# A change to a kernel

A Trainium2 kernel in raw Bass. Each change is traced through the code before it is run; then its result is given, and at the end why.

## The inputs

From the reference program:

~~~python
D_MODEL = 1024
BATCH = 1
SEQ = 256
DEPTH = 2
N_MIXERS = 2
N_ATTN_LAYERS = (DEPTH + 1) // 2
N_HGRN_LAYERS = DEPTH // 2
ATT_HEADS = 16
ATT_HEAD_DIM = 64
ATT_KV_HEADS = 2
Q_LORA_RANK = 256
IDX_HEADS = 8
IDX_DIM = 128
INDEX_TOPK = 256
Q_BLOCK = 128
ATT_KV_DIM = ATT_KV_HEADS * ATT_HEAD_DIM
ATT_IN_DIM = Q_LORA_RANK + 2 * ATT_KV_DIM + IDX_DIM + IDX_HEADS
HGRN_EXPAND = 128
HGRN_HEADS = D_MODEL // HGRN_EXPAND
HGRN_F_DIM = HGRN_HEADS * HGRN_EXPAND
HGRN_V_DIM = D_MODEL // HGRN_HEADS
HGRN_CHUNK = 64
HGRN_IN_DIM = 2 * HGRN_F_DIM + D_MODEL + D_MODEL
D_FF = -(-8 * D_MODEL // (3 * 256)) * 256
ROPE_THETA = 500000.0
ATT_ROT_DIM = ATT_HEAD_DIM // 4
IDX_ROT_DIM = IDX_DIM // 4
DEEPNORM_ALPHA = (2 * DEPTH) ** 0.25
DEEPNORM_BETA = (8 * DEPTH) ** -0.25
LN_EPS = 1e-5
RMS_EPS = 1e-6
DEPTH_2 = 1
N_HEADS = 16
HEAD_DIM = D_MODEL // N_HEADS
D_FF_2 = ((8 * D_MODEL // 3 + 255) // 256) * 256
CONV_WIDTH = 3
MOBA_BLOCK = 256
MOBA_TOPK = 3
MOBA_QCHUNK = 32
def setup_inputs(seed=0):
    out = dict(first_inputs(seed))
    for name, value in second_inputs(seed + 1).items():
        if name != "x":
            out[name + "_2"] = value
    return out
def setup_inputs(seed=0):
    import zlib
    import numpy as np
    out = dict(_drawn_inputs(seed))
    spreads = {}
    factors = {'att_g_cq': 8.0,
     'att_g_ik': 8.0,
     'att_b_ik': 8.0,
     'hgrn_lb_logits': 4.135,
     'hgrn_g_norm': 8.0,
     'attn_norm_2': 7.371,
     'ffn_norm_2': 3.898,
     'conv_b_2': 3.909,
     'final_norm_2': 2.871}
    for name, (base, spread) in spreads.items():
        noise = np.random.default_rng([zlib.crc32(name.encode()), seed]).standard_normal(out[name].shape)
        drawn = base * np.exp(spread * noise) if base else spread * noise
        out[name] = __import__('jax').numpy.asarray(drawn.astype(out[name].dtype))
    for name, factor in factors.items():
        out[name] = (out[name] * factor).astype(out[name].dtype)
    return out
~~~

## The kernel

This version passes the check below. Parts that the changes do not touch are left out, as marked.

~~~python
from contextlib import ExitStack
import numpy as np
import concourse.bass as bass
from concourse import mybir
F32 = mybir.dt.float32
F32R = mybir.dt.float32r
I32 = mybir.dt.int32
U8 = mybir.dt.uint8
ALU = mybir.AluOpType
ACT = mybir.ActivationFunctionType
AXX = mybir.AxisListType.X
P = 128
# ... lines 13 to 16 left out
HALF = D // 2
RING = 3
UNIT = 2048
# ... lines 20 to 27 left out
NFF = FF // FC
ALPHA = 4 ** 0.25
LN_EPS, RMS_EPS = 1e-5, 1e-6
HH, DH = 8, 128
# ... lines 32 to 54 left out
def weight_units(w):
# ... lines 56 to 58 left out
    def down(m, tiles):
        v = m.rearrange("(t p) n -> p t n", p=P)
        return [[(0, 2, D, v[:, 2 * j:2 * j + 2, :])] for j in range(tiles // 2)]
# ... lines 62 to 74 left out
N_A, N_H, N_M, N_F = 9, 20, 16, 3 * NFF
U_IN, U_IQ, U_UQ, U_AO = 0, 3, 4, 5
U_F0 = N_A
# ... lines 78 to 91 left out
def build(nc, w, out):
    ctx = ExitStack()
    with ctx:
# ... lines 95 to 97 left out
        def S(name):
            if name not in sems:
                sems[name] = ctx.enter_context(nc.semaphore(name))
            return sems[name]
        raw = sb("raw", [P, RING, UNIT])
        whi = sb("whi", [P, RING, UNIT], F32R)
        wlo = sb("wlo", [P, RING, UNIT], F32R)
# ... lines 105 to 217 left out
        units = {}
        for base, lst in ((U_IN, a_units), (U_H, h_units), (U_M, m_units)):
            for j, x in enumerate(lst):
                units[base + j] = x
# ... lines 222 to 239 left out
        def quarter(q):
            return slice(q * UNIT // 4, (q + 1) * UNIT // 4)
        def rope(eng, link, x, heads, half, c0):
            n_ = heads * half
            cos = trig[:, :, 0, c0:c0 + half].unsqueeze(2).broadcast_to([P, RT, heads, half])
            sin = trig[:, :, 1, c0:c0 + half].unsqueeze(2).broadcast_to([P, RT, heads, half])
            x1, x2 = x[:, :, :, 0:half], x[:, :, :, half:2 * half]
            r = [t[:, :, 0:n_].rearrange("p r (g c) -> p r g c", g=heads) for t in (rt1, rt2, rt3, rt4)]
            eng.tensor_tensor(r[0], x1, cos, ALU.mult)
            eng.tensor_tensor(r[1], x2, sin, ALU.mult)
            eng.tensor_tensor(r[2], x2, cos, ALU.mult)
            link(eng.tensor_tensor(r[3], x1, sin, ALU.mult))
            eng.tensor_tensor(x1, r[0], r[1], ALU.subtract)
            return eng.tensor_tensor(x2, r[2], r[3], ALU.add)
        def out_gates(eng, link, r):
            g = sg[:, r, :]
            link(eng.tensor_tensor(g, g, flat(bT)[:, r * D:(r + 1) * D], ALU.mult))
            gv = g.rearrange("p (g c) -> p g c", c=DH)
            return eng.tensor_tensor(gv, gv, gno.unsqueeze(1).broadcast_to([P, HH, DH]), ALU.mult)
        @block.sync
        def _(sp):
            def slot_free(u):
                if u >= RING:
                    sp.wait_ge(S("w_lo"), u - RING + 1)
            def load(u):
                slot_free(u)
                for o, t, c, view in units[u]:
                    dst = raw[:, u % RING, o:o + t * c].rearrange("p (t c) -> p t c", t=t)
                    sp.dma_start(dst, view).then_inc(S(f"w_loaded{u % RING}"), 16)
            def load_up(slot, i, j, gate, val):
                dst = raw[:, slot, :].rearrange("p (t s c) -> p t s c", t=4, s=2)
                for s, m in enumerate((gate, val)):
                    v = m.rearrange("(t p) n -> p t n", p=P)[:, 4 * j:4 * j + 4, bass.ds(i * FC, FC)]
                    sp.dma_start(dst[:, :, s, :], v).then_inc(S(f"w_loaded{slot}"), 16)
            def load_down(slot, i, down):
                dst = raw[:, slot, :].rearrange("p (t c) -> p t c", t=2)
                v = down.rearrange("(g t p) n -> p g t n", p=P, t=2)[:, bass.ds(i, 1), :, :]
                sp.dma_start(dst, v.rearrange("p g t n -> p (g t) n")).then_inc(S(f"w_loaded{slot}"), 16)
            def ffn(U, gate, val, down):
                for j in range(2):
                    slot_free(U + j)
                    load_up((U + j) % RING, 0, j, gate, val)
                with sp.Fori(1, NFF) as i:
                    for j in range(2):
                        sp.wait_ge(S("w_lo"), i * 3 + (U - 3 + j))
                        load_up((U + 2 + j) % RING, i, j, gate, val)
                    sp.wait_ge(S("w_lo"), i * 3 + (U - 1))
                    load_down((U + 4) % RING, i - 1, down)
                slot_free(U + N_F - 1)
# ... lines 289 to 300 stand in the diff
                load(u)
            ffn(U_F1, *w["ffn1"])
            for u in range(U_M, U_M + N_M):
                load(u)
            ffn(U_F2, *w["ffn2"])
            ov = out.rearrange("(r p) n -> p r n", p=P)
            for r in range(RT):
                sp.wait_ge(S("norm"), 4 * 5 + 2 * (r + 1))
                sp.dma_start(ov[:, r, :], h[:, r, :]).then_inc(S("stored"), 16)
            sp.wait_ge(S("stored"), 16 * RT)
        @block.gpsimd
        def _(pool):
            link = Chain(pool, S("pool_chain"))
            for r in range(RT):
                pool.dma_start(posi[:, r:r + 1].bitcast(I32),
                               w["positions"][r * P:(r + 1) * P].rearrange("(p o) -> p o", o=1)).then_inc(S("pos"), 16)
            pool.dma_start(inv, bc(w["inv"], P)).then_inc(S("pos"), 16)
# ... lines 318 to 323 stand in the diff
            pool.dma_start(relrow[0:HQ, :], w["rel_bias_2"]).then_inc(S("cst_loaded"), 16)
            pool.dma_start(cw4[0:44, 0:3, :], w["conv_w_2"].rearrange("j (c p) -> c j p", p=P))\
                .then_inc(S("cst_loaded"), 16)
            pool.dma_start(cw4[0:44, 3, :], w["conv_b_2"].rearrange("(c p) -> c p", p=P))\
                .then_inc(S("cst_loaded"), 16)
            link(pool.memset(mhalf[:, :], -0.5))
            def load_gb(k):
                name, a, b = GB[k]
                if k:
                    pool.wait_ge(S("norm"), 4 * k)
                if name == "ln_g":
                    pool.dma_start(gvec[:, :], bc(w["ln_g"][a, b], P)).then_inc(S("gb"), 16)
                    pool.dma_start(bvec[:, :], bc(w["ln_b"][a, b], P)).then_inc(S("gb"), 16)
                else:
                    pool.dma_start(gvec[:, :], bc(w[name], P)).then_inc(S("gb"), 16)
            def power(k):
                pool.wait_ge(S("ve"), k + 1)
                a, m = VE[k]
                pool.tensor_tensor(rstd[:, a:a + m], ve[:, a:a + m], mhalf[:, a:a + m], ALU.pow)\
                    .then_inc(S("rstd"), 1)
            def lo_part(u, part):
                s_ = u % RING
                if part == 0:
                    pool.wait_ge(S("w_lo"), u)
                    pool.wait_ge(S("w_hi"), u + 1)
                for q in (2 * part, 2 * part + 1):
                    ins = pool.tensor_tensor(wlo[:, s_, quarter(q)], raw[:, s_, quarter(q)],
# ... lines 351 to 359 stand in the diff
            pool.wait_ge(S("iacc"), 2 * HI)
            for c in (0, 256):
                last = pool.affine_select(out=score[:, c:c + P], in_=score[:, c:c + P], compare_op=ALU.is_ge,
                                          fill=CAUSAL_FILL, base=0, pattern=[[-1, P]], channel_multiplier=1)
            last.then_inc(S("score_causal"), 1)
            pool.wait_ge(S("trig"), 1)
            for f in range(2):
                pool.wait_ge(S("q_a"), f + 1)
                q_half = qr[:, :, f * HALF:(f + 1) * HALF].rearrange("p r (g c) -> p r g c", g=HQ // 2)
                rope(pool, link, q_half, HQ // 2, ROT, 0).then_inc(S("q_r"), 1)
                pool.wait_ge(S("q_r"), f + 1)
            pool.wait_ge(S("mask"), 1)
            for c in (0, 256):
                last = pool.affine_select(out=mask[:, c:c + P], in_=mask[:, c:c + P], compare_op=ALU.is_ge,
                                          fill=-NEG, base=0, pattern=[[-1, P]], channel_multiplier=1)
            last.then_inc(S("mask_causal"), 1)
            for r in range(RT):
                lo_part(U_F0 + 1, r)
                power(C_LN[0][r])
            load_gb(1)
            for r in range(RT):
                lo_part(U_H + 1, r)
                power(C_LN[1][r])
            pool.dma_start(lb, bc(w["hgrn_lb_logits"][0], P)).then_inc(S("lb_loaded"), 16)
            pool.dma_start(lb1, bc(w["hgrn_lb_logits"][1], P)).then_inc(S("lb_loaded"), 16)
            pool.dma_start(gno, bc(w["hgrn_g_norm"], P)).then_inc(S("lb_loaded"), 16)
            load_gb(2)
            pool.wait_ge(S("lb_loaded"), 48)
            pool.tensor_tensor(lb1, lb, lb1, ALU.subtract).then_inc(S("lb_diff"), 1)
            hf = dl2.rearrange("p a b -> p (a b)")[:, 0:P]
            for n_, m in enumerate((CHUNK,) + LEVELS):
                nb = P // (2 * m)
                link(pool.memset(hf, 0.0))
                link(pool.memset(hf.rearrange("p (b s m) -> p b s m", s=2, m=m)[:, :, 1, :], 1.0))
                v3 = hf.rearrange("p (b q) -> p b q", q=2 * m)
                link(pool.affine_select(out=v3, in_=v3, compare_op=ALU.is_ge, fill=0.0, base=0,
                                        pattern=[[-2 * m, nb], [0, 2 * m]], channel_multiplier=1))
                link(pool.affine_select(out=v3, in_=v3, compare_op=ALU.is_ge, fill=0.0, base=m - 1,
                                        pattern=[[2 * m, nb], [0, 2 * m]], channel_multiplier=-1))
                link(pool.tensor_copy(maskt[:, n_, :], hf))
            link(pool.tensor_copy(maskt[:, 7, :], ident[:, :]))
            link(pool.memset(ucum, 1.0))
            link(pool.affine_select(out=ucum, in_=ucum, compare_op=ALU.is_ge, fill=0.0, base=0,
                                    pattern=[[1, P]], channel_multiplier=-1))
            u3 = ucum[:, CHUNK:P]
            link(pool.affine_select(out=u3, in_=u3, compare_op=ALU.is_ge, fill=0.0, base=-CHUNK,
# ... lines 406 to 409 left out
            def exponents(l):
# ... lines 411 to 416 left out
                pool.tensor_tensor(dv[:, :, 0, :], mid, bv[:, :, 0, :], ALU.subtract).then_inc(S("lv_d"), 1)
                if l == 0:
                    pool.tensor_copy(dv[:, :, 1, :], bv[:, :, 1, :]).then_inc(S("lv_d"), 1)
                else:
                    pool.tensor_tensor(dv[:, :, 1, :], bv[:, :, 1, :], mid, ALU.subtract).then_inc(S("lv_d"), 1)
# ... lines 422 to 429 left out
            link(pool.tensor_tensor(dc[:, :, 0, :], end(0), bvc[:, :, 0, :], ALU.subtract))
            pool.tensor_tensor(dc[:, :, 0, :], dc[:, :, 0, :], end(1), ALU.add).then_inc(S("lv_d"), 1)
            pool.tensor_tensor(dc[:, :, 1, :], end(1), bvc[:, :, 1, :], ALU.subtract).then_inc(S("lv_d"), 1)
# ... lines 433 to 445 left out
            load_gb(3)
# ... lines 447 to 456 left out
            load_gb(4)
# ... lines 458 to 460 left out
            load_gb(5)
# ... lines 462 to 470 left out
        landed = []
        for u in range(U_ALL + RING):
# ... lines 473 to 475 left out
            landed.append(total[u % RING])
        def unit_len(u):
            return 8 * (IN_COLS - 512) if u == 2 else UNIT
        def hi(u, i=0):
            if u >= U_ALL:
                return
            s = u % RING
            step = landed[u + RING] - landed[u]
            nc.scalar.wait_ge(S(f"w_loaded{s}"), i * step + landed[u])
            if u >= RING:
                nc.scalar.wait_ge(S("w_used"), i * 3 + (u - RING + 1))
            n_ = unit_len(u)
            nc.scalar.activation(whi[:, s, 0:n_], raw[:, s, 0:n_], ACT.Copy).then_inc(S("w_hi"), 1)
        def lo(u, i=0):
            if u >= U_ALL:
                return
            s = u % RING
            n_ = unit_len(u)
            nc.vector.wait_ge(S("w_hi"), i * 3 + (u + 1))
            nc.vector.tensor_tensor(wlo[:, s, 0:n_], raw[:, s, 0:n_], whi[:, s, 0:n_].bitcast(F32),
                                    ALU.subtract).then_inc(S("w_lo"), 1)
        def hi_quarter(u, q):
            s = u % RING
            if q == 0:
                nc.scalar.wait_ge(S(f"w_loaded{s}"), landed[u])
                nc.scalar.wait_ge(S("w_used"), u - RING + 1)
            ins = nc.scalar.activation(whi[:, s, quarter(q)], raw[:, s, quarter(q)], ACT.Copy)
            if q == 3:
                ins.then_inc(S("w_hi"), 1)
        def lo_quarter(u, q):
            s = u % RING
            nc.vector.wait_ge(S("w_hi"), u + 1)
            ins = nc.vector.tensor_tensor(wlo[:, s, quarter(q)], raw[:, s, quarter(q)],
                                          whi[:, s, quarter(q)].bitcast(F32), ALU.subtract)
            if q == 3:
                ins.then_inc(S("w_lo"), 1)
        @block.scalar
        def _(act):
            ac = nc.scalar
# ... lines 515 to 519 left out
            def x_hi(name, k=4):
                for g in range(k):
                    e = ev[name] + g
                    turned(e)
                    ac.activation(flat(xhi[:, 2 * g:2 * g + 2, :]), TB[:, e % 2, :], ACT.Copy)\
                      .then_inc(S("x_hi"), 1)
            def x_hi_rows(name, r):
                for g in range(2):
                    e = ev[name] + 2 * r + g
                    turned(e)
                    ac.activation(xhi[:, 4 * g:4 * g + 4, r * P:(r + 1) * P],
                                  TB[:, e % 2, :].rearrange("p (k c) -> p k c", k=4), ACT.Copy)\
                      .then_inc(S("x_hi"), 1)
            squared = [0]
            def row_squares(r, ready):
                for f in range(2):
# ... lines 536 to 538 left out
                    squared[0] += 1
                    ac.activation(squares[:, f, :], h[:, r, f * HALF:(f + 1) * HALF], ACT.Square,
                                  accum_out=ve[:, 8 + 2 * r + f:9 + 2 * r + f]).then_inc(S("h_sq"), 1)
            def copy_turned(name, dst):
                for g in range(4):
                    e = ev[name] + g
                    turned(e)
                    ac.activation(flat(dst[:, 2 * g:2 * g + 2, :]), TB[:, e % 2, :], ACT.Copy)\
                      .then_inc(S("t_free"), 1)
            def attention(tag, between={}):
                for hd in range(HQ):
                    if hd in between:
                        hi_quarter(*between[hd])
                    act.wait_ge(S("amin" + tag), 2 * hd + 2)
                    for r, (a, b) in enumerate(((0, 128), (128, 384))):
                        ac.activation(pr[:, hd % 3, a:b], pr[:, hd % 3, a:b], ACT.Exp, scale=-1.0,
                                      bias=amin[:, hd, r:r + 1], accum_out=asum[:, hd, r:r + 1])\
                          .then_inc(S("prob" + tag), 1)
            def ffn(k, U, name):
                T0 = ev[name]
                def f_hi(i):
                    for f in range(2):
                        act.wait_ge(S("t_full"), i * 2 + (T0 + f + 1))
                        dst = xhi if isinstance(i, int) and i == NFF - 1 else fhi
                        ac.activation(dst[:, f, :], TB[:, (T0 + f) % 2, 0:T], ACT.Copy).then_inc(S("x_hi"), 1)
                def gates(i, u):
                    act.wait_ge(S("w_used"), i * 3 + (u + 1))
                    if not (k == 0 and isinstance(i, int) and i == 0):
                        act.wait_ge(S("hidden"), i + k * NFF)
                    sums = PA if isinstance(i, int) and i == 0 else PG
                    ac.activation(fe, sums[:, 0:2, 0:FC], ACT.Sigmoid).then_inc(S("gate"), 1)
                def step(i):
                    at = (lambda u: hi(u, i)) if not isinstance(i, int) else (lambda u: hi(u + 3 * i))
                    f_hi(i - 1)
                    at(U + 2)
                    gates(i, U)
                    at(U + 3)
                    if not isinstance(i, int):
                        at(U + 4)
                hi(U + 3)
                full(U + 1)
                gates(0, U)
                hi(U + 4)
                with act.Fori(1, NFF - 1) as i:
                    step(i)
                step(NFF - 1)
# ... lines 585 to 597 stand in the diff
            ac.activation(trig.rearrange("p a b c -> p (a b c)"), ang.rearrange("p a b c -> p (a b c)"),
                          ACT.Sin).then_inc(S("trig"), 1)
            full(1)
            ac.activation(pin[:, :, 0:512], PG[:, :, :], ACT.Copy).then_inc(S("pin"), 1)
            act.wait_ge(S("pin"), 1)
            for r in range(RT):
                ac.activation(sq[:, r, :], pin[:, r, 0:NQL], ACT.Square,
                              accum_out=ve[:, 8 + r:9 + r]).then_inc(S("ssq"), 1)
            hi(3)
            hi(4)
            turned(ev["cq"])
            ac.activation(flat(xhi[:, 0:2, :]), TB[:, ev["cq"] % 2, :], ACT.Copy).then_inc(S("x_hi"), 1)
            hi(5)
            full(U_IQ)
            ac.activation(qi[:, 0, :], flat(PA[:, 0:2, :]), ACT.Copy).then_inc(S("qi_a"), 1)
            e = ev["ki"]
            turned(e)
            ac.activation(flat(kT), TB[:, e % 2, :], ACT.Copy).then_inc(S("t_free"), 1)
            turned(e + 1)
            ac.activation(kiT, TB[:, (e + 1) % 2, 0:T], ACT.Copy).then_inc(S("t_free"), 1)
            copy_turned("qi", qiT)
            hi(6)
            for hd in range(HI):
                act.wait_ge(S("iscore"), hd + 1)
                if hd >= 2:
                    act.wait_ge(S("iacc"), 2 * (hd - 1))
                ac.activation(relu[:, hd % 2, :], PA[:, hd % 4, 0:384], ACT.Relu).then_inc(S("relu"), 1)
            for f in range(2):
                if f == 0:
                    act.wait_ge(S("first_q"), 1)
                else:
                    full(U_UQ)
                ac.activation(qr[:, :, f * HALF:(f + 1) * HALF],
                              PA[:, :, :].rearrange("p (f r) c -> p f r c", f=2)[:, f], ACT.Copy,
                              scale=-HD ** -0.5).then_inc(S("q_a"), 1)
            copy_turned("q", qT)
            act.wait_ge(S("ssq"), RT)
            ac.activation(sq[:, 0, 0:1], sq[:, 0, 0:1], ACT.Exp, scale=0.0)
            attention("", {3 + q: (7, q) for q in range(4)})
            x_hi("ao")
            for u in range(8, 11):
                hi(u)
            x_hi_rows("n1", 0)
            hi(U_F0 + 2)
            x_hi_rows("n1", 1)
            ffn(0, U_F0, "f0")
            x_hi_rows("n2", 0)
            hi(U_H + 2)
            x_hi_rows("n2", 1)
            act.wait_ge(S("lb_diff"), 1)
            ac.activation(lb, lb1, ACT.Sigmoid, scale=-1.0).then_inc(S("lb_sig"), 1)
            def gate(dst, j, ps, what):
                ac.activation(dst[:, :, j * HALF:(j + 1) * HALF], ps, ACT.Sigmoid).then_inc(S(what), 1)
            hi(U_H + 3)
            full(U_H + 1)
            gate(kr, 0, PG[:, :, :], "f_sig")
            hi(U_H + 4)
            hi(U_H + 5)
            full(U_H + 3)
            gate(kr, 1, PA[:, 0:2, :], "f_sig")
            hi(U_H + 6)
            hi(U_H + 7)
            full(U_H + 5)
            gate(qh, 0, PA[:, 2:4, :], "q_sig")
            hi(U_H + 8)
            hi(U_H + 9)
            full(U_H + 7)
            gate(qh, 1, PG[:, :, :], "q_sig")
            for j in range(2):
                act.wait_ge(S("fg"), j + 1)
                lv = lf[:, :, j * HALF:(j + 1) * HALF]
                ac.activation(lv, lv, ACT.Ln).then_inc(S("logf"), 1)
            hi(U_H + 10)
            hi(U_H + 11)
            full(U_H + 9)
            ac.activation(vi[:, :, 0:HALF], PA[:, 0:2, :], ACT.Copy).then_inc(S("vi"), 1)
            for b in range(4):
                act.wait_ge(S("cum"), b + 1)
                ac.activation(flat(bT[:, 2 * b:2 * b + 2, :]), PA[:, 2 + b % 2, :], ACT.Copy).then_inc(S("bT"), 1)
            hi(U_H + 12)
            copy_turned("hk", kTh)
            copy_turned("hq", qTh)
            def level_exp(l):
                act.wait_ge(S("lv_d"), {"cross": 14, 5: 16, 6: 18}.get(l) or 2 * l + 2)
                d = flat(level_buf(l))
                ac.activation(d, d, ACT.Exp).then_inc(S("lv_e"), 1)
            level_exp(0)
            hi(U_H + 13)
            full(U_H + 11)
            ac.activation(vi[:, :, HALF:D], PG[:, :, :], ACT.Copy).then_inc(S("vi"), 1)
            level_exp(1)
            hi(U_H + 14)
            level_exp(2)
            hi(U_H + 15)
            full(U_H + 13)
            ac.activation(sg[:, :, 0:HALF], PG[:, :, :], ACT.Copy).then_inc(S("g_raw"), 1)
            hi(U_H + 16)
            level_exp(3)
            level_exp(4)
            hi(U_H + 17)
# ... lines 698 to 701 left out
            ac.activation(sg[:, :, HALF:D], PG[:, :, :], ACT.Copy).then_inc(S("g_raw"), 1)
            hi(U_H + 18)
            act.wait_ge(S("g_raw"), 2)
            ac.activation(flat(bT), flat(sg), ACT.Sigmoid).then_inc(S("g_sig"), 1)
            for b in range(4):
                act.wait_ge(S("ho"), b + 1)
                ac.activation(flat(sqh)[:, b * 512:(b + 1) * 512], PA[:, b, :], ACT.Square)\
                  .then_inc(S("ho_sq"), 1)
            x_hi("ho")
            for u in range(U_HO + 3, U_F1 + 2):
                hi(u)
            x_hi_rows("n3", 0)
            hi(U_F1 + 2)
            x_hi_rows("n3", 1)
            ffn(1, U_F1, "f1")
            hi(U_M + 2)
# ... lines 718 to 724 left out
            for c in range(6):
                hi(U_M + 2 * c + 3)
                full(U_M + 2 * c + 1)
                dst = dsts[c][:, :, (c % 2) * HALF:(c % 2 + 1) * HALF]
                ac.activation(dst, banks[c % 3], ACT.Copy, scale=-HD ** -0.5 if c < 2 else 1.0)\
                  .then_inc(S("qkv"), 1)
                hi(U_M + 2 * c + 4)
# ... lines 732 to 735 left out
            for u in range(U_MO + 3, U_F2 + 2):
                hi(u)
# ... lines 738 to 740 left out
            hi(U_F2 + 2)
            x_hi_rows("y2", 1)
            U, T0 = U_F2, ev["f2"]
            def rows_out(i, u):
# ... lines 745 to 748 left out
                ac.activation(urow, sums[:, 0:2, :], ACT.Copy).then_inc(S("urow"), 1)
            def conv_first(i):
# ... lines 751 to 753 left out
                for s in range(2):
                    act.wait_ge(S("t_full"), i * 2 + (T0 + s + 1))
                    for f in range(2):
                        ac.activation(cv[:, 2 * s + f, :], TB[:, (T0 + s) % 2, f * T:(f + 1) * T], ACT.Identity,
                                      scale=cwi[:, 2, s, f:f + 1], bias=cwi[:, 3, s, f:f + 1])\
                          .then_inc(S("conv0"), 1)
            def conv_gate(i):
                act.wait_ge(S("t_free"), i * 2 + (T0 + 2))
                ac.activation(ce, cv[:, 0:2, :], ACT.Sigmoid).then_inc(S("cgate"), 1)
            def conv_hi(i):
# ... lines 764 to 767 left out
                ac.activation(dst[:, 0:2, :], fhT, ACT.Copy).then_inc(S("c_hi"), 1)
            def cstep(i):
                at = (lambda u: hi(u, i)) if not isinstance(i, int) else (lambda u: hi(u + 3 * i))
# ... lines 771 to 777 left out
            hi(U + 3)
# ... lines 779 to 789 left out
        def _(vec):
# ... lines 791 to 797 left out
            def lo_of_bank(dst, e, src_hi):
                nxhi[0] += 1
                vec.wait_ge(S("x_hi"), nxhi[0])
                ve_.tensor_tensor(dst, TB[:, e % 2, 0:dst.shape[1]], src_hi.bitcast(F32), ALU.subtract)\
# ... lines 802 to 805 left out
            def x_lo_rows(name, r):
                for g in range(2):
# ... lines 808 to 812 left out
                    ve_.tensor_tensor(dst, bank, src_hi.bitcast(F32), ALU.subtract).then_inc(S("t_free"), 1)
            def attention(tag, bias, between={}):
                o_at = lambda g: PG[:, g % 2, :].rearrange("p (h r c) -> p h r c", h=4, r=2)
                def minima(hd):
# ... lines 817 to 819 left out
                    for r, (a, b) in enumerate(((0, 128), (128, 384))):
# ... lines 821 to 870 left out
            def halves(step, sem=None):
                for f in range(2):
                    ins = step(slice(f * HALF, (f + 1) * HALF))
# ... lines 874 to 878 left out
            def ln_apply(k, r, call):
                vec.wait_ge(S("gb"), GB_COUNT[k])
                link(halves(lambda c: ve_.scalar_tensor_tensor(
                    out=h[:, r, c], in0=h[:, r, c], scalar=mv[:, r, 0:1], in1=gvec[:, c],
                    op0=ALU.subtract, op1=ALU.mult)))
# ... lines 884 to 906 left out
            def add_and_rms_norm(u, k, calls, dst, name=None):
                residual(1.0, u, 0, moment=False)
                mean_square(0)
                residual(1.0, u, 1, moment=False)
                vec.wait_ge(S("gb"), GB_COUNT[k])
                vec.wait_ge(S("added"), added[0])
                rms_apply(0, calls[0], dst, gvec, "norm")
                if name:
                    x_lo_rows(name, 0)
                mean_square(1)
                rms_apply(1, calls[1], dst, gvec, "norm")
                if name:
                    x_lo_rows(name, 1)
            def ffn(k, U, name):
                T0 = ev[name]
                x0 = nxhi[0]
                def f_lo(i):
                    for f in range(2):
                        vec.wait_ge(S("x_hi"), i * 2 + (x0 + f + 1))
                        last = isinstance(i, int) and i == NFF - 1
                        h_, l_ = (xhi, xlo) if last else (fhi, flo)
                        ve_.tensor_tensor(l_[:, f, :], TB[:, (T0 + f) % 2, 0:T], h_[:, f, :].bitcast(F32),
                                          ALU.subtract).then_inc(S("t_free"), 1)
                def hidden(i):
                    vec.wait_ge(S("gate"), i + (k * NFF + 1))
                    sums = PA if isinstance(i, int) and i == 0 else PG
                    ve_.tensor_tensor(fh, sums[:, 0:2, 0:FC], fe, ALU.mult).then_inc(S("vec_chain"), 1)
                    vec.wait_ge(S("vec_chain"), i + (c0 + 1))
                    ve_.tensor_tensor(fh, fh, sums[:, 0:2, FC:2 * FC], ALU.mult).then_inc(S("hidden"), 1)
                def step(i):
                    at = (lambda u: lo(u, i)) if not isinstance(i, int) else (lambda u: lo(u + 3 * i))
                    f_lo(i - 1)
                    at(U + 2)
                    hidden(i)
                    if not isinstance(i, int):
                        at(U + 3)
                        at(U + 4)
                c0 = link.n
                lo(U + 3)
                hidden(0)
                lo(U + 4)
                with vec.Fori(1, NFF - 1) as i:
                    step(i)
                step(NFF - 1)
                f_lo(NFF - 1)
                lo(U + 3 * NFF)
# ... lines 953 to 964 stand in the diff
            for r in range(RT):
                for s in range(2):
                    ins = ve_.tensor_scalar(ang[:, r, s, :], inv, posf[:, r:r + 1], None, ALU.mult)
            link(ins)
            for s in range(2):
                ins = ve_.tensor_scalar(turns[:, :, s, :], ang[:, :, s, :], 1 / (2 * np.pi), 0.25 * (1 - s),
                                        ALU.mult, ALU.add)
            link(ins)
            link(ve_.tensor_scalar(turns, turns, ROUND, ROUND, ALU.add, ALU.subtract))
            for part in (PI2_1, PI2_2, PI2_3):
                a2, t2 = (z.rearrange("p a b c -> p (a b c)") for z in (ang, turns))
                link(ve_.scalar_tensor_tensor(out=a2, in0=t2, scalar=-part, in1=a2, op0=ALU.mult, op1=ALU.add))
            link(ve_.tensor_scalar(ang[:, :, 0, :], ang[:, :, 0, :], np.pi / 2, None, ALU.add))
            lim = float(np.float32(3.1415925))
            ve_.tensor_scalar(ang, ang, lim, -lim, ALU.min, ALU.max).then_inc(S("ang"), 1)
            lo(2)
            vec.wait_ge(S("ssq"), RT)
            ve_.tensor_scalar(ve[:, 0:2], ve[:, 8:10], 1.0 / NQL, RMS_EPS, ALU.mult, ALU.add).then_inc(S("ve"), 1)
            e = ev["c0"]
            turned(e)
            ve_.tensor_copy(relT[0:BUCKETS, :], TB[0:BUCKETS, e % 2, 0:HQ]).then_inc(S("t_free"), 1)
            turned(e + 1)
            ve_.tensor_copy(cw[:, :, :], TB[:, (e + 1) % 2, 0:176].rearrange("p (j c) -> p j c", j=4))\
               .then_inc(S("t_free"), 1)
            vec.wait_ge(S("small"), 48)
            vec.wait_ge(S("rstd"), C_CQ + 1)
            vec.wait_ge(S("pin"), 1)
            for r in range(RT):
                ins = ve_.scalar_tensor_tensor(out=cqn[:, r, :], in0=pin[:, r, 0:NQL], scalar=rstd[:, r:r + 1],
                                               in1=gcq, op0=ALU.mult, op1=ALU.mult)
            ins.then_inc(S("cqn"), 1)
            lo(3)
            full(2)
            link(ve_.tensor_copy(pin[:, :, 512:IN_COLS], PA[:, 0:2, 0:IN_COLS - 512]))
            vec.wait_ge(S("reldist"), 1)
            ve_.tensor_scalar(relv[0:HQ, 0:T], PA[0:HQ, 2, 0:T], -1.0, None, ALU.mult).then_inc(S("relv"), 1)
            lo_of_bank(flat(xlo[:, 0:2, :]), ev["cq"], flat(xhi[:, 0:2, :]))
            for r in range(RT):
                ins = ve_.bn_stats(stats[:, r, 0, :], pin[:, r, C_KI:C_WI])
            link(ins)
            for r in range(RT):
                ins = ve_.bn_aggr(mv[:, 2 + r, :], stats[:, r, 0, :])
            link(ins)
            ve_.tensor_scalar(ve[:, 2:4], mv[:, 2:4, 1], LN_EPS, None, ALU.add).then_inc(S("ve"), 1)
            ve_.memset(relv[0:HQ, T:REL_W], -NEG).then_inc(S("relv"), 1)
# ... lines 1010 to 1013 left out
            for r in range(RT):
                kv_ = pin[:, r, C_KI:C_WI]
                ins = ve_.tensor_scalar(kv_, kv_, mv[:, 2 + r, 0:1], rstd[:, 2 + r:3 + r], ALU.subtract, ALU.mult)
# ... lines 1017 to 1031 left out
            lo(4)
            for hd in range(HI):
# ... lines 1034 to 1036 left out
                for r, (a, b) in enumerate(((0, 128), (128, 384))):
# ... lines 1038 to 1047 left out
            for k in range(TOPK // 8):
                src = score if k == 0 else left
                for find in (True, False):
                    for r, (a, b) in enumerate(((0, 128), (128, 384))):
# ... lines 1052 to 1066 left out
            for u in range(U_AO + 3, U_F0 + 1):
                lo(u)
            add_and_layer_norm(U_AO + 3, 0, "n1")
            vec.wait_ge(S("w_lo"), U_F0 + 2)
            lo(U_F0 + 2)
            ffn(0, U_F0, "f0")
            add_and_layer_norm(U_F0 + N_F - 1, 1, "n2")
            vec.wait_ge(S("w_lo"), U_H + 2)
            lo(U_H + 2)
            vec.wait_ge(S("lb_sig"), 1)
            link(ve_.tensor_scalar(lb1, lb, -1.0, 1.0, ALU.mult, ALU.add))
            def forget(j):
                cols = slice(j * HALF, (j + 1) * HALF)
                v = kr[:, :, cols]
                lbb = lb[:, cols].unsqueeze(1).broadcast_to([P, RT, HALF])
                lb1b = lb1[:, cols].unsqueeze(1).broadcast_to([P, RT, HALF])
# ... lines 1083 to 1085 left out
                ve_.tensor_scalar(lf[:, :, cols], v, 2.0 ** -63, None, ALU.max).then_inc(S("fg"), 1)
# ... lines 1087 to 1091 left out
            lo(U_H + 3)
            forget(0)
            lo(U_H + 4)
            lo(U_H + 5)
            forget(1)
            lo(U_H + 6)
            lo(U_H + 7)
            silu(0, PA[:, 2:4, :])
            lo(U_H + 8)
            lo(U_H + 9)
            silu(1, PG[:, :, :])
            lo(U_H + 10)
            lo(U_H + 11)
# ... lines 1105 to 1127 left out
            lo(U_H + 12)
# ... lines 1129 to 1132 left out
            lo(U_H + 13)
            products(1)
            take(0)
            lo(U_H + 14)
            products(2)
            lo(U_H + 15)
            take(1)
            take(2)
            lo(U_H + 16)
# ... lines 1142 to 1166 left out
            for b in range(4):
                vec.wait_ge(S("rstd"), C_HEADS + b + 1)
                for r in range(RT):
                    for c in range(2):
                        hd, g = 2 * b + c, 4 * b + 2 * r + c
                        cols = slice(hd * DH, (hd + 1) * DH)
                        ins = ve_.scalar_tensor_tensor(
                            out=oh[:, r, cols], in0=PA[:, b, (2 * r + c) * P:(2 * r + c + 1) * P],
                            scalar=rstd[:, g:g + 1], in1=sg[:, r, cols], op0=ALU.mult, op1=ALU.mult)
                ins.then_inc(S("oh"), 1)
            x_lo("ho")
            for u in range(U_HO + 1, U_F1 + 1):
                lo(u)
            add_and_layer_norm(U_HO + 3, 2, "n3")
            vec.wait_ge(S("w_lo"), U_F1 + 2)
            lo(U_F1 + 2)
# ... lines 1183 to 1201 left out
            vec.wait_ge(S("w_lo"), U_M + 2)
            for u in range(U_M + 2, U_M + 15):
                lo(u)
# ... lines 1205 to 1207 left out
            for u in range(U_MO + 3, U_F2 + 1):
                lo(u)
            add_and_rms_norm(U_MO + 3, 4, C_FFN, orow, "y2")
            vec.wait_ge(S("w_lo"), U_F2 + 2)
            lo(U_F2 + 2)
# ... lines 1213 to 1236 left out
            def conv_lo(i):
# ... lines 1238 to 1240 left out
                ve_.tensor_tensor(l_[:, 0:2, :], fhT, h_[:, 0:2, :].bitcast(F32), ALU.subtract)\
# ... lines 1242 to 1247 left out
            def step(i):
                at = (lambda u: lo(u, i)) if not isinstance(i, int) else (lambda u: lo(u + 3 * i))
# ... lines 1250 to 1257 left out
            lo(U + 3)
            step(1)
            with vec.Fori(2, NFF - 1) as i:
                step(i)
            step(NFF - 1)
            conv(NFF - 1)
            conv_hidden(NFF - 1)
            conv_lo(NFF - 1)
            link.n += NFF
            add_and_rms_norm(U_F2 + N_F - 1, 5, C_FINAL, h)
        @block.tensor
        def _(pe):
            mm = nc.tensor.matmul
            def t_bank(e):
                if e >= 2:
                    pe.wait_ge(S("t_free"), e - 1)
            def parts_ready(e):
                pe.wait_ge(S("t_free"), e + 1)
            def turn_rows(name, rows, ready=None, events=range(4)):
                for g in events:
                    e = ev[name] + g
                    t_bank(e)
                    if ready:
                        ready(g)
                    for k in range(2):
                        for r in range(RT):
                            last = nc.tensor.transpose(TB[:, e % 2, (2 * k + r) * P:(2 * k + r + 1) * P],
                                                       rows[:, r, (2 * g + k) * P:(2 * g + k + 1) * P], ident[:, :])
                    last.then_inc(S("t_full"), 1)
            def turn_row_tile(name, rows, r, ready):
                for g in range(2):
                    e = ev[name] + 2 * r + g
                    ready(r, g)
                    t_bank(e)
                    for k in range(4):
                        last = nc.tensor.transpose(TB[:, e % 2, k * P:(k + 1) * P],
                                                   rows[:, r, (4 * g + k) * P:(4 * g + k + 1) * P], ident[:, :])
                    last.then_inc(S("t_full"), 1)
            def products(dst, k, r, slot, cols, first, last_, xh=None, xl=None):
                xh, xl = (xhi if xh is None else xh), (xlo if xl is None else xl)
                rows = slice(r * P, (r + 1) * P)
                mm(dst, xl[:, k, rows], whi[:, slot, cols], start=first, stop=False)
                mm(dst, xh[:, k, rows], wlo[:, slot, cols], start=False, stop=False)
                return mm(dst, xh[:, k, rows], whi[:, slot, cols], start=False, stop=last_)
            def turn_and_up(u, bank, name, rows, ready):
                turn_row_tile(name, rows, 0, ready)
# ... lines 1304 to 1315 stand in the diff
                                parts_ready(ev[name] + 2 * r + k // 4)
                            last = products(bank(r), k, r, slot, slice(t * 512, (t + 1) * 512), k == 0, k == KT - 1)
                        if r == RT - 1:
                            last.then_inc(S("w_used"), 1)
            def up(u, bank, j=0, between=None, tiles=0):
                for s in range(2):
                    slot = (u + s) % RING
                    pe.wait_ge(S("w_lo"), j * 3 + (u + s + 1))
                    for t in range(4):
                        k = 4 * s + t
                        if between and k == tiles:
                            between()
                        for r in range(RT):
                            last = products(bank(r), k, r, slot, slice(t * 512, (t + 1) * 512), k == 0, k == KT - 1)
                    last.then_inc(S("w_used"), 1)
            def down(u, k0, first, last_, j=0, xh=None, xl=None, ends=True, between=None):
                slot = u % RING
                pe.wait_ge(S("w_lo"), j * 3 + (u + 1))
                def tile(t, r):
                    for f in range(2):
                        ins = products(PA[:, 2 * r + f, :], k0 + t, r, slot,
                                       slice(t * D + f * 512, t * D + (f + 1) * 512),
                                       first and t == 0, last_ and t == 1, xh, xl)
                    return ins
                if between:
                    for r in range(RT):
                        for t in range(2):
                            last = tile(t, r)
                        if r == 0:
                            between()
                    last.then_inc(S("w_used"), 1)
                    return
                if not (last_ and ends):
                    for t in range(2):
                        for r in range(RT):
                            last = tile(t, r)
                    last.then_inc(S("w_used"), 1)
                    return
                for r in range(RT):
                    for f in range(2):
                        for t in range(2):
                            last = products(PA[:, 2 * r + f, :], k0 + t, r, slot,
                                            slice(t * D + f * 512, t * D + (f + 1) * 512), False, t == 1, xh, xl)
                        last.then_inc(S("w_used" if r and f else "rows_part"), 1)
            def attention(tag, keys, value, second_half=None):
                e0 = ev["pt" + tag]
                def logits(hd):
                    if hd >= 4:
                        pe.wait_ge(S("amin" + tag), 2 * (hd - 3))
                    rows = slice(HD * (hd % 2), HD * (hd % 2) + HD)
                    for r, (a, n_) in enumerate(((0, 128), (128, 256))):
# ... lines 1367 to 1404 left out
            def ffn(U, x_name, rows, ready, turn, hidden_ready, tiles):
# ... lines 1406 to 1412 left out
                up(U + 2, bank, 0, lambda: turn(0), tiles)
# ... lines 1414 to 1444 left out
            pe.wait_ge(S("w_lo"), 3)
            for k in range(KT):
                for r in range(RT):
                    last = products(PA[:, r, 0:136], k, r, 2, slice(k * 136, (k + 1) * 136), k == 0, k == KT - 1)
# ... lines 1449 to 1483 left out
            pe.wait_ge(S("w_lo"), U_UQ + 1)
            for f in range(2):
                for r in range(RT):
                    for t in range(2):
                        last = products(PA[:, 2 * f + r, :], t, r, U_UQ % RING,
                                        slice(t * D + f * HALF, t * D + (f + 1) * HALF), t == 0, t == 1)
# ... lines 1490 to 1523 left out
            for b in range(4):
                for r in range(RT):
                    for c in range(2):
                        rows = slice(r * P, (r + 1) * P)
# ... lines 1528 to 1561 left out
            for b in range(4):
                pe.wait_ge(S("lv_taken"), 32)
                pe.wait_ge(S("aT2"), 2)
                for c in range(2):
                    hd = 2 * b + c
                    cols = slice(hd * DH, (hd + 1) * DH)
                    o0, o1 = (PA[:, b, (2 * r + c) * P:(2 * r + c + 1) * P] for r in range(RT))
                    mm(o0, aT[:, 0, hd, :], vi[:, 0, cols], start=True, stop=True)
                    mm(o1, aT[:, 2, hd, :], vi[:, 0, cols], start=True, stop=False)
                    last = mm(o1, aT[:, 1, hd, :], vi[:, 1, cols], start=False, stop=True)
# ... lines 1572 to 1630 left out
~~~

## The check

Each version is built for the chip and then run in the instruction-level simulator with its race detector on. The run must end, and the outputs must be finite and agree with the reference within bounds. A version can fail by a data race, a semaphore race, a deadlock, NaN or inf, wrong values, a read of memory that it has not written, or a refusal by the build. The simulator fills memory that was never written with NaN and refuses most reads of bytes that still belong to an earlier tile.

## Change 1, to the kernel above

~~~diff
--- before.py
+++ after.py
@@ -289,12 +289,13 @@
                 load_down((U + N_F - 1) % RING, NFF - 1, down)
             hv = w["x"].rearrange("(r p) n -> p r n", p=P)
             sp.dma_start(h[:, 0, :], hv[:, 0, :]).then_inc(S("x_loaded0"), 16)
-            _, tiles, cols, view = units[0][0]
-            for g, landed_ in enumerate(("first_loaded", "w_loaded0")):
-                dst = raw[:, 0, g * UNIT // 2:(g + 1) * UNIT // 2].rearrange("p (t c) -> p t c", c=cols)
-                sp.dma_start(dst, view[:, 2 * g:2 * g + 2, :]).then_inc(S(landed_), 16)
+            for u in range(2):
+                _, tiles, cols, view = units[u][0]
+                for g, landed_ in enumerate(("first_loaded", f"w_loaded{u}")):
+                    dst = raw[:, u, g * UNIT // 2:(g + 1) * UNIT // 2].rearrange("p (t c) -> p t c", c=cols)
+                    sp.dma_start(dst, view[:, 2 * g:2 * g + 2, :]).then_inc(S(landed_), 16)
             sp.dma_start(h[:, 1, :], hv[:, 1, :]).then_inc(S("x_loaded1"), 16)
-            for u in range(1, N_A):
+            for u in range(2, N_A):
                 load(u)
             ffn(U_F0, *w["ffn0"])
             for u in range(U_H, U_H + N_H):
@@ -318,6 +319,7 @@
             link(pool.memset(ident[:, :], 0.0))
             pool.affine_select(out=ident[:, :], in_=ident[:, :], compare_op=ALU.not_equal, fill=1.0, base=0,
                                pattern=[[-1, P]], channel_multiplier=1).then_inc(S("ident"), 1)
+            pool.wait_ge(S("w_loaded1"), 16)
             for dst, src in ((gcq, w["att_g_cq"]), (gki, w["att_g_ik"]), (bki, w["att_b_ik"])):
                 pool.dma_start(dst, bc(src, P)).then_inc(S("small"), 16)
             pool.dma_start(hot[0:BUCKETS, :], w["hot"]).then_inc(S("cst_loaded"), 16)
@@ -351,9 +353,9 @@
                                              whi[:, s_, quarter(q)].bitcast(F32), ALU.subtract)
                 if part:
                     ins.then_inc(S("w_lo"), 1)
-            load_gb(0)
             power(C_CQ)
             power(C_KEY)
+            load_gb(0)
             pool.wait_ge(S("relv"), 2)
             pool.dma_start(rel_dram, relv[0:HQ, :].unsqueeze(1).broadcast_to([HQ, P, REL_W]))\
                 .then_inc(S("rel_out"), 16)
@@ -585,13 +587,12 @@
                 f_hi(NFF - 1)
                 hi(U + 3 * NFF + 1)
             x_hi_rows("x", 0)
-            first = slice(0, UNIT // 2)
-            act.wait_ge(S("first_loaded"), 16)
-            ac.activation(whi[:, 0, first], raw[:, 0, first], ACT.Copy).then_inc(S("first_hi"), 1)
-            act.wait_ge(S("w_loaded0"), landed[0])
-            second = slice(UNIT // 2, UNIT)
-            ac.activation(whi[:, 0, second], raw[:, 0, second], ACT.Copy).then_inc(S("w_hi"), 1)
-            hi(1)
+            first, second = slice(0, UNIT // 2), slice(UNIT // 2, UNIT)
+            for u in range(2):
+                act.wait_ge(S("first_loaded"), 16 * (u + 1))
+                ac.activation(whi[:, u, first], raw[:, u, first], ACT.Copy).then_inc(S("first_hi"), 1)
+                act.wait_ge(S(f"w_loaded{u}"), landed[u])
+                ac.activation(whi[:, u, second], raw[:, u, second], ACT.Copy).then_inc(S("w_hi"), 1)
             x_hi_rows("x", 1)
             hi(2)
             act.wait_ge(S("ang"), 1)
@@ -953,12 +954,12 @@
                 link.n += NFF
                 nxhi[0] += 2 * NFF
             x_lo_rows("x", 0)
-            for part, made, done in ((slice(0, UNIT // 2), "first_hi", "first_lo"),
-                                     (slice(UNIT // 2, UNIT), "w_hi", "w_lo")):
-                vec.wait_ge(S(made), 1)
-                ve_.tensor_tensor(wlo[:, 0, part], raw[:, 0, part], whi[:, 0, part].bitcast(F32), ALU.subtract)\
-                   .then_inc(S(done), 1)
-            lo(1)
+            for u in range(2):
+                for part, made, done in ((slice(0, UNIT // 2), "first_hi", "first_lo"),
+                                         (slice(UNIT // 2, UNIT), "w_hi", "w_lo")):
+                    vec.wait_ge(S(made), u + 1)
+                    ve_.tensor_tensor(wlo[:, u, part], raw[:, u, part], whi[:, u, part].bitcast(F32), ALU.subtract)\
+                       .then_inc(S(done), 1)
             x_lo_rows("x", 1)
             vec.wait_ge(S("pos"), 48)
             link(ve_.tensor_copy(posf, posi.bitcast(I32)))
@@ -1304,12 +1305,12 @@
                 for r in range(RT):
                     for s in range(2):
                         slot = (u + s) % RING
-                        if r == 0 and u + s > 0:
+                        if r == 0 and u > 0:
                             pe.wait_ge(S("w_lo"), u + s + 1)
                         for t in range(4):
                             k = 4 * s + t
-                            if r == 0 and u + s == 0 and t % 2 == 0:
-                                pe.wait_ge(S("w_lo" if t else "first_lo"), 1)
+                            if r == 0 and u == 0 and t % 2 == 0:
+                                pe.wait_ge(S("w_lo" if t else "first_lo"), s + 1)
                             if r == 0 and k == 6:
                                 turn_row_tile(name, rows, 1, ready)
                             if k % 4 == 0:
~~~

### Trace

1. Hunks in order.
   - Sync: unit 1 is now loaded as two halves of `raw[:, 1, :]`. The first halves of units 0 and 1 both increment `first_loaded`. The second halves increment `w_loaded0` and `w_loaded1`. The plain loads start at unit 2.
   - Pool: `pool.wait_ge(S("w_loaded1"), 16)` is added before the `small` and `cst_loaded` DMAs.
   - Pool: `load_gb(0)` moves behind `power(C_CQ)` and `power(C_KEY)`. It touches `gvec`, `bvec`, `gb`, `ve` and `rstd`.
   - Scalar: `whi` slots 0 and 1 are made in halves, with `first_loaded` thresholds 16 and 32, and with `first_hi` and `w_hi` increments.
   - Vector: `wlo` slots 0 and 1 are made in halves, with waits on `first_hi` and `w_hi` at 1 and 2.
   - Tensor: for u == 0 the waits per half tile group are on `first_lo` or `w_lo` at `s + 1`.

2. Shapes of the split loads. UNIT is 2048, so g = 0 gives columns 0:1024 and g = 1 gives 1024:2048. `products` for these units uses `slice(t * 512, (t + 1) * 512)` with t up to 3, so a unit is 4 tiles of 512. Each half is `view[:, 2*g:2*g+2, :]`, [128, 2, 512], against a destination of [128, 2, 512]. The halves of slot 1 tile the old destination exactly. The definition of the attention units is left out, but the PE use fixes this layout for unit 1. The shapes close.

3. Count on `w_loaded1`. Before, unit 1's load gave 16 per piece. Now only the second half increments `w_loaded1`, also by 16. The computation of `landed` is left out. With one piece per unit `landed[1]` is 16, and the total for the slot is unchanged, so later thresholds for units 4, 7 and so on keep their values. This closes on the shape found in step 2.

4. Count on `first_loaded`. The sync stream for u = 0, 1 issues:
   - u = 0, g = 0: `raw[:, 0, 0:1024]`, `first_loaded` += 16
   - u = 0, g = 1: `raw[:, 0, 1024:2048]`, `w_loaded0` += 16
   - u = 1, g = 0: `raw[:, 1, 0:1024]`, `first_loaded` += 16
   - u = 1, g = 1: `raw[:, 1, 1024:2048]`, `w_loaded1` += 16

   Between the first and third no `sp.wait_ge` stands. Both are therefore in flight together on one semaphore, and the semaphore can climb to 32.

5. Who waits on it? Scalar executes `act.wait_ge(S("first_loaded"), 16 * (u + 1))`: threshold 16 for u = 0, then 32 for u = 1. Is 16 proof that unit 0's first half has landed? The Trainium skill's DMA page says that a DMA increments by one per SDMA engine as each finishes, that completion is not FIFO per issuing engine, and that two DMAs in flight sharing a semaphore can meet an intermediate threshold through the later one's early completions. An example is 15 increments from the u = 0 copy and 1 from the u = 1 copy: the total is 16 with one engine's share of `raw[:, 0, 0:1024]` still missing. Then `ac.activation(whi[:, 0, first], raw[:, 0, first], ACT.Copy)` reads unlanded bytes.

6. Could another wait in front of that activation close it? The activation is preceded by `x_hi_rows("x", 0)`, which needs the PE transposes of `h[:, 0, :]`. Those rest on `x_loaded0`, a DMA issued earlier on the same queue. That orders nothing about the weight copies. The `w_loaded0` wait comes after the first activation, and it concerns another DMA. Before the change only one DMA incremented `first_loaded`, so 16 was its full count. Now nothing separates the two increments. The suspicion holds: the wait at 16 can be met by different increments.

7. The wait at 32 for u = 1. Total increments are 2 × 16 = 32, so 32 means both halves have landed. It is sound.

8. The pool wait. `w_loaded1` reaches 16 through u = 1, g = 1. The next increment on that semaphore is from unit 4, whose `slot_free(4)` waits for `w_lo` >= 2. The second `w_lo` comes after `w_hi` 2, and `w_hi` 2 comes after scalar's wait on `w_loaded1`. So only unit 1's copy can satisfy 16. For a deadlock, sync would have to depend on pool before this DMA. The lines before it are unconditional DMAs. `ident` is incremented before the pool wait, so the transposes proceed. No cycle.

9. The `load_gb(0)` move. `power(C_CQ)` waits for `ve` >= C_CQ + 1, which vector produces after `ssq`, with no `gb` wait among the printed lines. The visible `gb` consumers, `ln_apply` and `add_and_rms_norm`, run after the attention part. Vector waits for `small` 48, and pool issues those DMAs before `power`. For the key norm, `ve` follows the `cqn` work, which needs `rstd`, supplied by the first `power`. No cycle appears.

10. Scalar to vector. `first_hi` goes to 1 then 2 from one in-order engine, and `w_hi` likewise. Vector waits `u + 1` on each before reading that half of `raw` and `whi`. `raw` of slot 1's first half is covered through `first_hi` 2, which is behind `first_loaded` 32. These close on `vec.wait_ge(S(made), u + 1)`.

11. Vector to tensor. At r = 0, u = 0: s = 0, t = 0 waits `first_lo` 1; t = 2 waits `w_lo` 1; s = 1, t = 0 waits `first_lo` 2; t = 2 waits `w_lo` 2. Tiles 0 and 1 of a slot are its columns 0:1024, and 2 and 3 the rest, matching the halves. At r = 1 the same slots were already awaited. For u > 0, the condition `r == 0 and u > 0` keeps `w_lo` >= u + s + 1. All thresholds match.

12. Ranking. The only fault found is the `first_loaded` wait at 16 with two unordered DMAs incrementing that semaphore. Its ambiguity is structural and is met at scalar's first weight conversion. The possible stale read of `raw[:, 0, first]` is its consequence on some timings, a data race by effect, but the root event is a wait that different increments can meet. The forecast is a semaphore race on `first_loaded`; a detector that took same-queue DMAs as ordered would be the way to pass.

Verdict before the run: it fails with a semaphore race (chance of passing: 10 in 100).

### Result

The version failed with a semaphore race.

~~~text
SemaphoreRace: Activation (I-574) waits for semaphore $101 first_loaded >= 16, which can be met by SP (I-53) (incremented it to 16) and also by SP (I-55) (incremented it to 32): on hardware the wait may pass after either.
~~~

## Trying a fix

Step 5 of the trace found this fault. I-574 is Activation's wait for `first_loaded` >= 16; I-53 and I-55 are the SP copies of units 0 and 1 that raise it to 16 and 32. Giving each of these two copies its own semaphore keeps both split loads unserialised.

~~~diff
--- before.py
+++ after.py
@@ -292,5 +292,5 @@
             for u in range(2):
                 _, tiles, cols, view = units[u][0]
-                for g, landed_ in enumerate(("first_loaded", f"w_loaded{u}")):
+                for g, landed_ in enumerate((f"first_loaded{u}", f"w_loaded{u}")):
                     dst = raw[:, u, g * UNIT // 2:(g + 1) * UNIT // 2].rearrange("p (t c) -> p t c", c=cols)
                     sp.dma_start(dst, view[:, 2 * g:2 * g + 2, :]).then_inc(S(landed_), 16)
@@ -590,5 +590,5 @@
             first, second = slice(0, UNIT // 2), slice(UNIT // 2, UNIT)
             for u in range(2):
-                act.wait_ge(S("first_loaded"), 16 * (u + 1))
+                act.wait_ge(S(f"first_loaded{u}"), 16)
                 ac.activation(whi[:, u, first], raw[:, u, first], ACT.Copy).then_inc(S("first_hi"), 1)
                 act.wait_ge(S(f"w_loaded{u}"), landed[u])
~~~

`first_loaded0` and `first_loaded1` each receive one DMA's 16, so each wait for 16 has one source and names the half that is read next. One more semaphore is taken; S creates it on demand. Left-out lines could still hide a second fault around the moved `load_gb(0)` or the new Pool wait, but unit 4's increment of `w_loaded1` follows the counted one, and the `first_lo` and `w_lo` counts close. A pass is likely. Chance of passing: 90 in 100.

The patched version passed the check.

The run confirms that the race on `first_loaded` is gone and that nothing it hid shows in the simulator; the patched version was not run on a chip. The patch cures the fault: each wait for 16 now covers exactly one copy. It gives up no overlap and no part of the change, at the price of one more semaphore. The two edits were run together, so neither is proven alone.

## Why change 1 failed

The rule that decides the case is the one on the Trainium skill's DMA page: two DMAs in flight on one semaphore can pass a wait before the earlier one has landed, and stale partitions from this were observed on trn2. Before the change a single copy incremented `first_loaded`, so 16 was its full count. A chip could be harmed too: the activation could convert stale bytes of `raw[:, 0, first]` into `whi`.

The trace in hindsight. Step 5 decided it, with step 4's list of increments; step 6 rightly showed that the `w_loaded0` wait comes too late. Steps 2 and 3 rested on left-out lines, the definition of the attention units and the computation of `landed`; step 9 relied on printed lines only for `gb` and `ve`. The patched version keeps the pool wait, the moved `load_gb(0)` and the half-wise `first_hi` and `first_lo` counts, so what steps 8 to 11 concluded holds in the simulator's check. On a chip these are not run.

To carry over. When a change adds a second DMA to a semaphore whose consumer waits for a partial total, check that the second is issued only after a wait for the first one's full count; otherwise give each in-flight DMA its own semaphore, or let the consumer wait for the sum of both counts before it reads either.
